# Transformer blocks with gated feed-forwards, three attention kinds and conditional modulation

A Trainium2 kernel in raw Bass, and a series of changes to it. Each change is traced through the code, then its result is given.

The kernel gives each engine its own instruction stream and orders the streams only with semaphores. The sync queue loads weight units into the three-slot ring `raw`; the scalar engine copies each unit into `w_hi` (`hi_ready`), the vector engine writes the remainder into `w_lo` (`lo_ready`), and the tensor engine multiplies from both and counts `unit_done`. `x` is turned into `xT` by transposes through PSUM, and every norm passes squares, sums, roots and scaled tiles between the scalar, tensor and vector engines. The attention stages run as software pipelines whose steps sit between projection units and share the eight banks of `ps`. The GpSimd queue loads the modulation weights, and the final tiles are turned back, after which the sync queue stores them.

## The inputs

The reference program's inputs, by name, type and shape:

~~~text
x: float32 [1, 256, 1024]
norm_ffn1: float32 [1, 1024]
ffn1_gate: float32 [1, 1024, 2816]
ffn1_up: float32 [1, 1024, 2816]
ffn1_down: float32 [1, 2816, 1024]
norm_mix: float32 [1, 1024]
w_in: float32 [1, 1024, 5888]
w_up_a: float32 [1, 256, 1024]
w_up_b: float32 [1, 512, 1024]
w_out: float32 [1, 1024, 1024]
norm_ffn2: float32 [1, 1024]
ffn2_gate: float32 [1, 1024, 2816]
ffn2_up: float32 [1, 1024, 2816]
ffn2_down: float32 [1, 2816, 1024]
norm_final: float32 [1024]
c_2: float32 [1, 1024]
positions_2: int32 [1, 256]
ada_w_2: float32 [2, 1024, 6144]
ada_b_2: float32 [2, 6144]
norm1_g_2: float32 [2, 1024]
norm2_g_2: float32 [2, 1024]
wqkv_a_2: float32 [1, 1024, 1280]
q_norm_a_2: float32 [1, 64]
k_norm_a_2: float32 [1, 64]
sinks_a_2: float32 [1, 16]
wo_a_2: float32 [1, 1024, 1024]
wqkv_b_2: float32 [1, 1024, 3072]
wo_b_2: float32 [1, 1024, 1024]
w_gate_2: float32 [2, 1024, 2816]
w_up_2: float32 [2, 1024, 2816]
w_down_2: float32 [2, 2816, 1024]
~~~

## The kernel

This version passes the check below. Parts that the changes do not touch are left out, as marked.

~~~python
from contextlib import ExitStack
import numpy as np
import concourse.bass as bass
from concourse import mybir
F32 = mybir.dt.float32
F32R = mybir.dt.float32r
I32 = mybir.dt.int32
ALU = mybir.AluOpType
ACT = mybir.ActivationFunctionType
AX = mybir.AxisListType
P = 128
T = 256
D = 1024
C = D // P
HD = 64
F = 2816
PAIRS = F // T
EPS = 1e-6
RING = 3
UNIT = 2048
FFN_UNITS = 3 * PAIRS
SEG = 384
ADA = 1024
ADA_N = 6 * D // ADA
ADA_UNITS = ADA_N * C
MOD_TILES = 16
BIG = 1e33
NEG = -1e30
TWO_PI = 2.0 * np.pi
STAGES = [("ffn0", FFN_UNITS), ("w_in", 23), ("w_up", 3), ("w_out", 4), ("ffn1", FFN_UNITS),
          ("qkv_a", 5), ("wo_a", 4), ("ffn2", FFN_UNITS), ("qkv_b", 12), ("wo_b", 4), ("ffn3", FFN_UNITS)]
BASE, TOTAL = {}, 0
# ... lines 33 to 45 left out
X_BEFORE_NORM = ["init", "ffn0", "w_out", "ffn1", "norm3", "wo_a", "ffn2", "wo_b"]
C_IDENT, C_ONES, C_BLOCK, C_ROT, C_TRI, C_INVF, C_EPS = 0, 128, 256, 384, 512, 640, 641
C_DIST = 644
N_DIST = 4
C_ALL = C_DIST + N_DIST * SEG
# ... lines 51 to 91 left out
STICK_AFTER = [2, 4, 5, 7, 8, 10, 11]
STREAM_BANKS = (0, 7)
W_IN_BANKS = [0, 1, 2] * 3 + [0, 1] + [0] * 11 + [2]
DSA_FIRST = 10
SCORES, TURNED = 2, 5
PV = ((1,), (1, 0))
GQA_STEPS = [(), (), (0,), (1, 2), (3, 4), (5, 6, 7, 8, 9, 10)]
SUM_BANKS, ROT_BANKS = [4, 6, 4, 4, 4], [7, 2, 7, 7, 7]
K_DUP = 10
# ... lines 101 to 111 left out
def program(nc, inp, out):
    with ExitStack() as ctx:
        def sb(name, shape, dt=F32):
            return ctx.enter_context(nc.sbuf_tensor(name, shape, dt))
        def sem(name):
            return ctx.enter_context(nc.semaphore(name))
# ... lines 118 to 159 left out
        ps = ctx.enter_context(nc.psum_tensor("ps", [P, 8, 512], F32))
        ident, ones = const[:, C_IDENT:C_IDENT + P], const[:, C_ONES:C_ONES + P]
        block_ones, rot = const[:, C_BLOCK:C_BLOCK + P], const[:, C_ROT:C_ROT + P]
        tri = const[:, C_TRI:C_TRI + P]
        eps = const[:, C_EPS:C_EPS + 1]
        def qk_tiles(g):
            return slice(8, 9) if g == 0 else slice(2 * g - 2, 2 * g)
        def dist(i):
            return const[:, C_DIST + i * SEG:C_DIST + (i + 1) * SEG]
        w_loaded = [sem(f"w_loaded{i}") for i in range(RING)]
        ada_loaded = [sem(f"ada_loaded{i}") for i in range(3)]
        hi_ready, lo_ready, unit_done = sem("hi_ready"), sem("lo_ready"), sem("unit_done")
        ada_used = sem("ada_used")
        const_in, dist_in, mask2_in = sem("const_in"), sem("dist_in"), sem("mask2_in")
        x_loaded, vec_loaded = sem("x_loaded"), sem("vec_loaded")
        cond_in, sinks_in, pos_in = sem("cond_in"), sem("sinks_in"), sem("pos_in")
        vec_ps, vec_ready, cond_ready = sem("vec_ps"), sem("vec_ready"), sem("cond_ready")
        x_ps, x_new = sem("x_ps"), sem("x_new")
        sq_ready, ss_done, std_ready = sem("sq_ready"), sem("ss_done"), sem("std_ready")
        rstd_ready, t_ready = sem("rstd_ready"), sem("t_ready")
        h_hi, h_lo = sem("h_hi"), sem("h_lo")
        silu_done, hid_done, hidhi_done, hidlo_done = (sem("silu_done"), sem("hid_done"), sem("hidhi_done"),
                                                       sem("hidlo_done"))
        acc_done = sem("acc_done")
        proj_out = sem("proj_out")
        vt_done, v_ready = sem("vt_done"), sem("v_ready")
        mod_ps, mod_sum, mod_done, modg_done = sem("mod_ps"), sem("mod_sum"), sem("mod_done"), sem("modg_done")
        up_done = sem("up_done")
        gates_ready, merge_a, merge_b, merge_m = sem("gates_ready"), sem("merge_a"), sem("merge_b"), sem("merge_m")
        qk_ss, qk_std, qk_rstd, rot_ready = sem("qk_ss"), sem("qk_std"), sem("qk_rstd"), sem("rot_ready")
        qk_rot, qk_sin, qk_cos, k_sum = sem("qk_rot"), sem("qk_sin"), sem("qk_cos"), sem("k_sum")
        qk_done, k_dup = sem("qk_done"), sem("k_dup")
        rope_v, rope_s, rope_a = sem("rope_v"), sem("rope_s"), sem("rope_a")
        out_ps, out_ready, stored = sem("out_ps"), sem("out_ready"), sem("stored")
        A = [{n: sem(f"at{k}_{n}") for n in ("scores", "moved", "max", "nmax", "exp", "sink", "sum", "rcp",
                                             "probs", "turned", "copied", "pv", "out")} for k in (1, 2)]
        S = {n: sem(f"st_{n}") for n in ("z", "zm", "abs", "e", "ln", "sp", "c", "ex", "a", "pv", "out")}
        block = ctx.enter_context(nc.Block())
        def wait(eng, s, n):
            if not isinstance(n, int) or n > 0:
                eng.wait_ge(s, n)
        def ffn_gate(f, p):
            u0 = BASE[f"ffn{f}"]
            return u0 if isinstance(p, int) and p == 0 else p * 3 + (u0 - 1)
        def ffn_down(f, p):
            u0 = BASE[f"ffn{f}"]
            return u0 + FFN_UNITS - 1 if isinstance(p, int) and p == PAIRS - 1 else p * 3 + (u0 + 4)
        def ffn_slots(f, first):
            u0 = BASE[f"ffn{f}"]
            return [(u0 + k) % RING for k in ((0, 1, 2) if first else (2, 3, 4))]
        LOOPED = (PAIRS - 3) // 2
        ADA_PER = 3
        @block.sync
        def _(sp):
            sp.dma_start(x_in[:, :, :], inp["x"].rearrange("(t p) d -> p t d", p=P)).then_inc(x_loaded, 16)
            def load(u, slot, src):
                if isinstance(u, int):
                    wait(sp, lo_ready, u - RING + 1)
                else:
                    sp.wait_ge(lo_ready, u - (RING - 1))
                n = src.shape[1]
                sp.dma_start(raw[:, slot, :].rearrange("p (c n) -> p c n", c=n), src).then_inc(w_loaded[slot], 16)
            def columns(name, first):
                w = inp[name].rearrange("(c p) n -> p c n", p=P)
                return w[:, :, bass.ds(first, T)]
            def rows(name, first):
                w = inp[name].rearrange("(c p) n -> p c n", p=P)
                return w[:, bass.ds(first, 2), :]
            def ffn(f):
                names = ("ffn1_gate", "ffn1_up", "ffn1_down"), ("ffn2_gate", "ffn2_up", "ffn2_down"), \
                    ("w_gate_0", "w_up_0", "w_down_0"), ("w_gate_1", "w_up_1", "w_down_1")
                gate, up, down = names[f]
                def pair(p, first=False):
                    g, u, d = ffn_slots(f, first)
                    load(ffn_gate(f, p), g, columns(gate, p * T))
                    load(ffn_gate(f, p) + 1, u, columns(up, p * T))
                    if not first:
                        load(ffn_down(f, p - 1), d, rows(down, (p - 1) * 2))
                pair(0, True)
                pair(1)
                with sp.Fori(0, LOOPED) as i:
                    pair(i * 2 + 2)
                    pair(i * 2 + 3)
                pair(PAIRS - 1)
                load(ffn_down(f, PAIRS - 1), ffn_down(f, PAIRS - 1) % RING, rows(down, (PAIRS - 1) * 2))
# ... lines 245 to 257 left out
            run("w_out", "w_out", 0, 4)
            sp.wait_ge(merge_m, 4)
            sp.dma_start(pos_i[:, :], inp["positions"].partition_broadcast(P)).then_inc(pos_in, 16)
            ffn(1)
            sp.wait_ge(A[0]["moved"], 8)
            sp.dma_start(const[:, C_DIST:C_DIST + 2 * SEG], inp["masks"]).then_inc(mask2_in, 16)
            for n in range(5):
                u = BASE["qkv_a"] + n
# ... lines 266 to 273 left out
            for t in range(2):
                sp.wait_ge(out_ready, 2 * (t + 1))
                sp.dma_start(out[t * P:(t + 1) * P, :], out_sb[:, t, :]).then_inc(stored, 16)
            sp.wait_ge(stored, 32)
        @block.gpsimd
        def _(pool):
            for layer in range(2):
                w = inp[f"ada_w_{layer}"].rearrange("(p k) n -> p (k n)", p=P)
                for s in range(3):
                    n = ADA_UNITS * layer + s
                    if n >= 3:
                        pool.wait_ge(ada_used, n - 2)
                    pool.dma_start(ada_raw[:, s, :], w[:, s * ADA:(s + 1) * ADA]).then_inc(ada_loaded[s], 16)
                with pool.Fori(1, ADA_UNITS // 3) as i:
                    for s in range(3):
                        pool.wait_ge(ada_used, i * 3 + (ADA_UNITS * layer + s - 2))
                        pool.dma_start(ada_raw[:, s, :], w[:, bass.ds(i * (3 * ADA) + s * ADA, ADA)]) \
                            .then_inc(ada_loaded[s], 16)
        @block.scalar
        def _(act):
            act.dma_start(const[:, 0:C_DIST], inp["const"][:, 0:C_DIST]).then_inc(const_in, 16)
            act.dma_start(vec_in[0:66, 0, :], inp["gains"]).then_inc(vec_loaded, 16)
            act.dma_start(vec_in[0:96, 1, :], inp["ada_b"].rearrange("(a b) -> a b", b=P)).then_inc(vec_loaded, 16)
            act.dma_start(cond[:, :], inp["c"].rearrange("(p k) -> p k", k=C)).then_inc(cond_in, 16)
            act.dma_start(const[:, C_DIST:], inp["const"][:, C_DIST:]).then_inc(dist_in, 16)
            act.dma_start(sinks[:, :], inp["sinks"].partition_broadcast(P)).then_inc(sinks_in, 16)
            def hi(u, slot, base=None):
                if isinstance(u, int):
                    if u >= TOTAL:
                        return
                    act.wait_ge(w_loaded[slot], 16 * (u // RING + 1))
                    wait(act, unit_done, u - RING + 1)
                else:
                    i, per, first = base
                    act.wait_ge(w_loaded[slot], i * (16 * per // RING) + 16 * (first // RING + 1))
                    act.wait_ge(unit_done, u - (RING - 1))
                act.activation(w_hi[:, slot, :], raw[:, slot, :], ACT.Copy).then_inc(hi_ready, 1)
            def ffn(f):
                def pair(p, par, loop=None):
                    first = loop is None and p == 0
                    g, u, d = ffn_slots(f, first)
                    ug = ffn_gate(f, p)
                    def ahead(k, slot):
                        if loop is None:
                            hi(ug + k + RING, (ug + k) % RING)
                        else:
                            i, q = loop
                            hi(ug + (k + RING), slot, (i, 6, ffn_gate(f, q) + k + RING))
                    act.wait_ge(unit_done, ug + 1)
                    if loop is not None or p >= 2:
                        act.wait_ge(hid_done, p + (f * PAIRS - 1))
                    act.activation(silu_g[:, par, :], ps[:, par, :], ACT.Silu).then_inc(silu_done, 1)
                    ahead(0, g)
                    act.wait_ge(hid_done, p + (f * PAIRS + 1))
                    if loop is not None or p >= 2:
                        act.wait_ge(unit_done, ffn_down(f, p - 2) + 1)
                    act.activation(hid_hi[:, par, :], hid[:, par, :], ACT.Copy).then_inc(hidhi_done, 1)
                    ahead(1, u)
                    if not first:
                        ahead(2, d)
                pair(0, 0)
                pair(1, 1)
                with act.Fori(0, LOOPED) as i:
                    pair(i * 2 + 2, 0, (i, 2))
                    pair(i * 2 + 3, 1, (i, 3))
                if f == 1:
                    sincos()
                pair(PAIRS - 1, 0)
            def sqrt_table():
                act.activation(eps_root[:, :], eps, ACT.Sqrt)
            def squares(n, i):
                act.wait_ge(x_new, X_AFTER[X_BEFORE_NORM[n]] - (6 - 2 * i if n >= 4 else 3 - i))
                act.activation(tmp[:, 2 * i:2 * i + 2, :], xT[:, 2 * i:2 * i + 2, :], ACT.Square).then_inc(sq_ready, 1)
            def norm(n, shift=None, in_place=False, squared=0, then=None):
                for i in range(squared, 4):
                    squares(n, i)
                if squared < 4:
                    sqrt_table()
                act.wait_ge(ss_done, n + 1)
                act.activation(std[:, :], ps[:, 0, 0:T], ACT.Sqrt, bias=eps, scale=1.0 / D).then_inc(std_ready, 1)
                if in_place:
                    return
                base, t0 = H_BASE[f"norm{n}"], 8 * (n - (n > 3))
                for c in range(C):
                    act.wait_ge(t_ready, t0 + c + 1)
                    if shift is None:
                        act.activation(h_hi_t[:, c, :], tmp[:, c, :], ACT.Copy).then_inc(h_hi, 1)
                    else:
                        act.activation(h_hi_t[:, c, :], tmp[:, c, :], ACT.Identity, bias=shift[:, c:c + 1]) \
                            .then_inc(h_hi, 1)
                if then is not None:
                    hi(then + RING, then % RING)
# ... lines 366 to 375 left out
            def attention(k, jobs):
# ... lines 377 to 404 left out
                def copy_y(j):
# ... lines 406 to 411 left out
                    i.then_inc(a["out"], 1)
                def step(t):
                    if 0 <= t - 2 < len(jobs):
                        copy_probs(t - 2)
                    if t < len(jobs):
                        exps(t)
                    if t >= 3:
                        copy_y(t - 3)
                return step
            def stick():
# ... lines 422 to 433 left out
                def copy_y(j):
# ... lines 435 to 437 left out
                    i.then_inc(S["out"], 1)
                def step(t):
                    if t < 8:
                        log_sum(t)
                    if 0 <= t - 3 < 8:
                        copy_y(t - 3)
# ... lines 444 to 463 left out
            def sincos():
                act.wait_ge(rope_v, 7)
                act.activation(rope[:, 1, :], rope[:, 3, :], ACT.Sin).then_inc(rope_a, 1)
                act.activation(rope[:, 0, :], rope[:, 4, :], ACT.Sin).then_inc(rope_a, 1)
            def qk_root(g):
                act.wait_ge(qk_ss, g + 1)
                if g == 0:
                    act.activation(qk_sq[:, 9, :], ps[:, SUM_BANKS[g], 0:T], ACT.Sqrt, bias=eps, scale=1.0 / HD) \
                        .then_inc(qk_std, 1)
                else:
                    act.activation(q_rstd[:, :, 4 * g - 4:4 * g], ps[:, SUM_BANKS[g], 0:8].rearrange(
                        "p (t h) -> p t h", t=2), ACT.Sqrt, bias=eps, scale=1.0 / HD).then_inc(qk_std, 1)
            def duplicate_k():
                act.wait_ge(qk_done, 1)
                for kv in range(2):
                    for half in range(2):
                        i = act.activation(qkv[half * HD:half * HD + HD, K_DUP + kv, :],
                                           qkv[kv * HD:kv * HD + HD, 8, :], ACT.Copy)
                i.then_inc(k_dup, 1)
            def project(stage, n):
                for j in range(4):
                    u = BASE[stage] + j
                    if j < 3:
                        hi(u + RING, u % RING)
                    squares(n, j)
                sqrt_table()
            act.wait_ge(const_in, 16)
            for i in range(4):
                squares(0, i)
            sqrt_table()
            for u in range(2):
                hi(u, u)
            norm(0, squared=4, then=-1)
            act.wait_ge(cond_in, 16)
            act.activation(cond[:, :], cond[:, :], ACT.Silu).then_inc(cond_ready, 1)
            ffn(0)
            norm(1, then=BASE["w_in"] - 1)
            for j in range(3):
                copy_out("w_in", j, j)
            with act.Fori(0, 2) as i:
                for s in range(3):
                    u0 = BASE["w_in"] + 3 + s
                    act.wait_ge(unit_done, i * 3 + (u0 + 1))
                    act.activation(qkv[:, bass.ds(i * 6 + (2 * (3 + s)), 2), :],
                                   ps[:, s, :].rearrange("p (c n) -> p c n", c=2), ACT.Copy).then_inc(proj_out, 1)
                    hi(i * 3 + (u0 + RING), u0 % RING, (i, 3, u0 + RING))
            step = attention(0, attention_jobs_1())
            for n in range(9, 23):
                u = BASE["w_in"] + n
# ... lines 513 to 523 left out
            for c in range(C):
                act.wait_ge(merge_m, c // 2 + 1)
                act.activation(h_hi_t[:, c, :], qkv[:, 30 + c, :], ACT.Copy).then_inc(h_hi, 1)
            hi(BASE["w_up"] + 2 + RING, (BASE["w_up"] + 2) % RING)
            project("w_out", 2)
            norm(2, squared=4, then=BASE["ffn1"] - 1)
            ffn(1)
            norm(3, in_place=True)
            norm(4, shift=mod[:, 0, 0:8], then=BASE["qkv_a"] - 1)
            step = attention(1, attention_jobs_2())
            for n in range(6):
                if n < 5:
                    u = BASE["qkv_a"] + n
                    act.wait_ge(unit_done, u + 1)
                    two = ps[:, n % 2, :].rearrange("p (c n) -> p c n", c=2)
                    t = qk_tiles(n)
                    act.activation(qk_sq[:, t, :], two[:, 0:t.stop - t.start, :], ACT.Square)
                    act.activation(qkv[:, t.start:t.start + 2, :], two, ACT.Copy).then_inc(proj_out, 1)
                    if n < 2:
                        hi(u + RING, u % RING)
                if n == 1:
                    qk_root(0)
                for t in GQA_STEPS[n]:
                    step(t)
                    if t == 7:
                        hi(u + RING, u % RING)
                    for c in (range(3) if t == 5 else (t - 3,) if t > 5 else ()):
                        act.wait_ge(A[1]["out"], c + 1)
                        act.activation(h_hi_t[:, c, :], qkv[:, c, :], ACT.Copy).then_inc(h_hi, 1)
                if 1 <= n < 5:
                    qk_root(n)
                if n == 1:
                    duplicate_k()
                if 2 <= n < 4:
                    hi(u + RING, u % RING)
            project("wo_a", 5)
            norm(5, shift=mod[:, 0, 24:32], squared=4, then=BASE["ffn2"] - 1)
            ffn(2)
            norm(6, shift=mod[:, 1, 0:8], then=BASE["qkv_b"] - 1)
            stick()
            project("wo_b", 7)
            norm(7, shift=mod[:, 1, 24:32], squared=4, then=BASE["ffn3"] - 1)
            ffn(3)
        @block.vector
        def _(dve):
            V = nc.vector
            def lo(u, slot):
                if isinstance(u, int):
                    if u >= TOTAL:
                        return
                dve.wait_ge(hi_ready, u + 1)
                V.tensor_tensor(w_lo[:, slot, :], raw[:, slot, :], w_hi[:, slot, :].bitcast(F32), ALU.subtract) \
                    .then_inc(lo_ready, 1)
# ... lines 577 to 649 left out
            def gated_add(c, bank, gate):
                V.scalar_tensor_tensor(xT[:, c, :], ps[:, bank, (c % 2) * T:(c % 2 + 1) * T], gate, xT[:, c, :],
                                       ALU.mult, ALU.add).then_inc(x_new, 1)
            def norm(n, gain, shift=None, in_place=False, then=None):
                dve.wait_ge(std_ready, n + 1)
                V.reciprocal(rstd[:, :], std[:, :]).then_inc(rstd_ready, 1)
                dve.wait_ge(rstd_ready, n + 1)
                dve.wait_ge(x_new, X_AFTER[X_BEFORE_NORM[n]])
                def scaled(c):
                    i = V.scalar_tensor_tensor((xT if in_place else tmp)[:, c, :], xT[:, c, :], gain[:, c:c + 1],
                                               rstd[:, :], ALU.mult, ALU.mult)
                    i.then_inc(x_new if in_place else t_ready, 1)
                if in_place:
                    for c in range(C):
                        scaled(c)
                    return
                scaled(0)
                scaled(1)
                for c in range(C):
                    if c + 2 < C:
                        scaled(c + 2)
                    dve.wait_ge(h_hi, H_BASE[f"norm{n}"] + c + 1)
                    V.scalar_tensor_tensor(h_lo_t[:, c, :], tmp[:, c, :], 0.0 if shift is None else shift[:, c:c + 1],
                                           h_hi_t[:, c, :].bitcast(F32), ALU.add, ALU.subtract).then_inc(h_lo, 1)
                if then is not None:
                    lo(then + RING, then % RING)
            def split_lo(name, src, n, tiles=None):
                for c in range(n) if tiles is None else tiles:
                    dve.wait_ge(h_hi, H_BASE[name] + c + 1)
                    h = y_tile(n, c)
                    V.tensor_tensor(h_lo_t[:, h, :], src(c), h_hi_t[:, h, :].bitcast(F32), ALU.subtract) \
                        .then_inc(h_lo, 1)
            def mod_part(layer, j):
# ... lines 683 to 688 left out
                bias = ada_bT[:, 48 * layer + MOD_TILES * j:48 * layer + MOD_TILES * (j + 1)]
                V.tensor_tensor(mod[:, layer, part], mod[:, layer, part], bias, ALU.add).then_inc(mod_done, 1)
            def gains(layer, which, gain):
                dve.wait_ge(mod_done, 3 * layer + 2 * which + 1)
# ... lines 693 to 695 left out
            def turned_values(count, tile, bank):
                dve.wait_ge(vt_done, count + 1)
                V.tensor_copy(qkv[:, tile:tile + 2, :], ps[:, bank, :].rearrange("p (c n) -> p c n", c=2)) \
                    .then_inc(v_ready, 1)
            def attention(k, jobs):
                a = A[k]
# ... lines 702 to 744 left out
                def back(j):
# ... lines 746 to 749 left out
                    if k == 1:
                        V.tensor_tensor(stat[:, b, 8:12], stat[:, b, 8:12], stat[:, b, 12:16], ALU.add) \
                            .then_inc(a["sum"], 1)
                        dve.wait_ge(a["sum"], j + 1)
                    V.reciprocal(stat[:, b, 0:4:step], stat[:, b, 8:12:step]).then_inc(a["rcp"], 1)
                    dve.wait_ge(a["rcp"], j + 1)
                    if joint:
# ... lines 757 to 766 left out
            def merge():
# ... lines 768 to 796 left out
                lo(BASE["w_up"] + 2 + RING, (BASE["w_up"] + 2) % RING)
            def angles():
                magic = 1.5 * 2.0 ** 23
                c1 = 6.28125
# ... lines 801 to 830 left out
                chain(V.tensor_scalar(rope[:, 4, :], rope[:, 2, :], -1.0, float(np.pi / 2), ALU.mult, ALU.add))
            def qk_rope(g):
                t = qk_tiles(g)
                n = t.stop - t.start
                gain = vec_t[:, 65:66] if g == 0 else vec_t[:, 64:65]
                dve.wait_ge(rope_a, 2)
                cos = rope[:, 0:1, :].broadcast_to([P, n, T])
                sin = rope[:, 1:2, :].broadcast_to([P, n, T])
                dve.wait_ge(qk_rot, g + 1)
                V.tensor_tensor(qk_sq[:, t, :], ps[:, ROT_BANKS[g], 0:n * T].rearrange("p (c n) -> p c n", c=n), sin,
                                ALU.mult).then_inc(qk_sin, 1)
                V.scalar_tensor_tensor(qkv[:, t, :], qkv[:, t, :], gain, cos, ALU.mult, ALU.mult).then_inc(qk_cos, 1)
                dve.wait_ge(qk_std, g + 1)
                root = qk_sq[:, 9, :] if g == 0 else q_rstd[:, :, 4 * g - 4:4 * g]
                V.reciprocal(root, root).then_inc(qk_rstd, 1)
                dve.wait_ge(qk_sin, g + 1)
                dve.wait_ge(qk_cos, g + 1)
                i = V.tensor_tensor(qkv[:, t, :], qkv[:, t, :], qk_sq[:, t, :], ALU.add)
                if g == 0:
                    i.then_inc(k_sum, 1)
                    dve.wait_ge(k_sum, 1)
                    dve.wait_ge(qk_rstd, 1)
                    i = V.tensor_tensor(qkv[:, 8, :], qkv[:, 8, :], qk_sq[:, 9, :], ALU.mult)
                i.then_inc(qk_done, 1)
            def stick():
# ... lines 856 to 863 left out
                def softplus(j):
                    dve.wait_ge(S["ln"], j + 1)
                    V.scalar_tensor_tensor(sp_buf[:, j % 2], z_buf[:, j % 4], 0.0, sp_buf[:, j % 2],
                                           ALU.max, ALU.add).then_inc(S["sp"], 1)
                def exponent(j):
                    dve.wait_ge(S["c"], j + 1)
                    V.tensor_tensor(z_buf[:, j % 4], z_buf[:, j % 4], ps[:, 3:5, 0:SEG], ALU.subtract) \
                        .then_inc(S["ex"], 1)
                def step(t):
                    if 0 <= t - 2 < 8:
                        exponent(t - 2)
                    if 0 <= t - 1 < 8:
                        softplus(t - 1)
                    if t < 8:
                        masked(t)
                for n in range(12):
                    u = BASE["qkv_b"] + n
                    if n in STICK_AFTER:
                        step(STICK_AFTER.index(n))
                    lo(u + RING, u % RING)
                    if n in (4, 7, 10):
                        turned_values(6 + n // 3 - 1, 16 + 2 * (n // 3 - 1), 6)
                turned_values(6 + 3, 22, 6)
                for t in range(len(STICK_AFTER), 11):
                    step(t)
                    split_lo("y3", lambda c: qkv[:, c, :], 8, range(5) if t == 8 else (t - 4,) if t > 8 else ())
                split_lo("y3", lambda c: qkv[:, c, :], 8, (7,))
            for b in range(4):
                dve.wait_ge(x_ps, b + 1)
                V.tensor_copy(xT[:, 2 * b:2 * b + 2, :], ps[:, b, :].rearrange("p (c n) -> p c n", c=2)) \
                    .then_inc(x_new, 1)
            lo(0, 0)
            dve.wait_ge(vec_ps, 1)
            V.tensor_copy(vec_t[:, :], ps[:, 4, 0:66]).then_inc(vec_ready, 1)
            V.tensor_copy(ada_bT[:, :], ps[:, 4, P:P + 96]).then_inc(vec_ready, 1)
            dve.wait_ge(vec_ready, 2)
            norm(0, vec_t[:, 0:8])
            for u in range(1, RING):
                lo(u, u)
            dve.wait_ge(cond_ready, 1)
            ffn(0)
            norm(1, vec_t[:, 8:16], then=BASE["w_in"] - 1)
            for j in range(3):
                lo(BASE["w_in"] + j + RING, (BASE["w_in"] + j) % RING)
                for m in (30 + 2 * j, 31 + 2 * j):
                    ada(m, m % 3, m % ADA_N, m // ADA_N)
            with dve.Fori(0, 2) as i:
                for s in range(3):
                    lo(i * 3 + (BASE["w_in"] + 3 + s + RING), (BASE["w_in"] + s) % RING)
                    for e in range(2):
                        m = 36 + 2 * s + e
                        ada(i * 6 + m, m % 3, m % ADA_N, i + m // ADA_N, loop=(i, m))
# ... lines 916 to 932 left out
            for j in range(4):
                u = BASE["w_out"] + j
                dve.wait_ge(unit_done, u + 1)
                V.tensor_tensor(xT[:, 2 * j:2 * j + 2, :], xT[:, 2 * j:2 * j + 2, :],
                                ps[:, j, :].rearrange("p (c n) -> p c n", c=2), ALU.add).then_inc(x_new, 1)
                if j < 3:
                    lo(u + RING, u % RING)
                    mod_part(0, j)
            norm(2, vec_t[:, 16:24], then=BASE["ffn1"] - 1)
            gains(0, 0, vec_t[:, 32:40])
            gains(0, 1, vec_t[:, 48:56])
            ffn(1)
            norm(3, vec_t[:, 24:32], in_place=True)
            dve.wait_ge(modg_done, 2)
            norm(4, mod_g[:, 0, 0, :], shift=mod[:, 0, 0:8], then=BASE["qkv_a"] - 1)
            dve.wait_ge(sinks_in, 16)
            dve.wait_ge(mask2_in, 16)
            front, back = attention(1, attention_jobs_2())
            for n in range(6):
                u = BASE["qkv_a"] + min(n, 4)
                if n < 2:
                    lo(u + RING, u % RING)
                if n == 1:
                    qk_rope(0)
                    dve.wait_ge(vt_done, 6)
                    V.tensor_copy(qkv[:, 9, :], ps[:, 5, 0:T]).then_inc(v_ready, 1)
                for t in GQA_STEPS[n]:
                    if t < 8:
                        front(t)
                    if 0 <= t - 1 < 8:
                        back(t - 1)
                    if t == 8:
                        lo(u + RING, u % RING)
                    split_lo("y2", lambda c: qkv[:, c, :], 8, range(3) if t == 6 else (t - 4,) if t > 6 else ())
                if 1 <= n < 5:
                    qk_rope(n)
                if 2 <= n < 4:
                    lo(u + RING, u % RING)
            split_lo("y2", lambda c: qkv[:, c, :], 8, (7,))
            for j in range(4):
                u = BASE["wo_a"] + j
                dve.wait_ge(unit_done, u + 1)
                for c in (2 * j, 2 * j + 1):
                    gated_add(c, 4 + j, mod[:, 0, 16 + c:17 + c])
                if j < 3:
                    lo(u + RING, u % RING)
            norm(5, mod_g[:, 0, 1, :], shift=mod[:, 0, 24:32], then=BASE["ffn2"] - 1)
            ffn(2)
            dve.wait_ge(modg_done, 3)
            norm(6, mod_g[:, 1, 0, :], shift=mod[:, 1, 0:8], then=BASE["qkv_b"] - 1)
            mod_part(1, 1)
            stick()
            dve.wait_ge(mod_done, 5)
            for j in range(4):
                u = BASE["wo_b"] + j
                dve.wait_ge(unit_done, u + 1)
                for c in (2 * j, 2 * j + 1):
                    gated_add(c, j, mod[:, 1, 16 + c:17 + c])
                if j < 3:
                    lo(u + RING, u % RING)
                if j == 0:
                    mod_part(1, 2)
                    gains(1, 1, vec_t[:, 56:64])
            dve.wait_ge(modg_done, 4)
            norm(7, mod_g[:, 1, 1, :], shift=mod[:, 1, 24:32], then=BASE["ffn3"] - 1)
            ffn(3)
            for b in range(4):
# ... lines 1000 to 1002 left out
        def _(pe):
            TE = nc.tensor
# ... lines 1005 to 1026 left out
            def ffn(f, h_base):
# ... lines 1028 to 1054 left out
                for b in range(4):
# ... lines 1056 to 1060 left out
                    i.then_inc(acc_done if b < 3 else unit_done, 1)
            def norm(n):
                for i in range(4):
                    pe.wait_ge(sq_ready, 4 * n + i + 1)
                    for c in (2 * i, 2 * i + 1):
                        m = TE.matmul(ps[:, 0, 0:T], ones, tmp[:, c, :], start=(c == 0), stop=(c == C - 1))
                m.then_inc(ss_done, 1)
            def values(tiles, bank):
                for k in range(0, len(tiles), 2):
                    for e, t in enumerate(tiles[k:k + 2]):
                        for jt in range(2):
                            m = TE.transpose(ps[:, bank + k // 2, e * T + jt * P:e * T + jt * P + P],
                                             qkv[:, t, jt * P:(jt + 1) * P], ident)
                    m.then_inc(vt_done, 1)
# ... lines 1075 to 1084 left out
            def attention(k, jobs):
                a = A[k]
                def scores(j):
# ... lines 1088 to 1090 left out
                        pe.wait_ge(qk_done, 2 + j // 2)
                        pe.wait_ge(k_dup, 1)
                    wait(pe, a["moved"], j)
                    for s, (q, kt, _, rows_, _, _, _, _) in enumerate(jobs[j][1]):
                        TE.matmul(ps[:, SCORES + s, 0:P], qkv[rows_, q, 0:P], qkv[rows_, kt, 0:P], start=True,
                                  stop=True, skip_group_check=True)
                        m = TE.matmul(ps[:, SCORES + s, P:SEG], qkv[rows_, q, P:T], qkv[rows_, kt, :], start=True,
                                      stop=True, skip_group_check=True)
                    m.then_inc(a["scores"], 1)
                def turn(j):
                    b = j % 3
                    pe.wait_ge(a["probs"], j + 1)
                    wait(pe, a["copied"], j)
                    for s in range(len(jobs[j][1])):
                        for blk in range(3):
                            m = TE.transpose(ps[:, TURNED + s, blk * P:(blk + 1) * P],
                                             soft[:, b, s, blk * P:(blk + 1) * P], ident)
                    m.then_inc(a["turned"], 1)
                def pv(j):
                    joint, segs, _ = jobs[j]
                    pe.wait_ge(v_ready, 6 if k == 1 else 3 if j < 4 else 5)
                    pe.wait_ge(a["copied"], j + 1)
                    wait(pe, a["out"], j + 1 - len(PV[k]))
                    if k == 1 and j < 2:
                        pe.wait_ge(proj_out, 28)
                    bank = PV[k][j % len(PV[k])]
                    for s, seg in enumerate(segs):
                        at_, v = 0 if joint else s * T, seg[2]
                        TE.matmul(ps[:, bank, at_:at_ + T], qkv[:, v, 0:P], probT[:, s, 0:T],
# ... lines 1120 to 1122 left out
                    m.then_inc(a["pv"], 1)
                def step(t):
                    if t < len(jobs):
                        scores(t)
                    if 0 <= t - 3 < len(jobs):
                        pv(t - 3)
                    if 0 <= t - 2 < len(jobs):
                        turn(t - 2)
# ... lines 1131 to 1152 left out
            def stick():
# ... lines 1154 to 1163 left out
                def c(j):
                    pe.wait_ge(S["sp"], j + 1)
                    wait(pe, S["ex"], j)
                    for s in range(2):
# ... lines 1168 to 1172 left out
                def pv(j):
                    pe.wait_ge(S["a"], j + 1)
                    pe.wait_ge(v_ready, 6 + j // 2 + 1)
                    wait(pe, S["out"], j)
                    for s in range(2):
# ... lines 1178 to 1182 left out
                def turn_v(g):
                    pe.wait_ge(proj_out, 28 + 3 * g + 3)
                    wait(pe, v_ready, 6 + g)
                    values([16 + 2 * g, 17 + 2 * g], 6)
                def step(t):
                    if t < 8:
                        z(t)
                    if 0 <= t - 1 < 8:
                        c(t - 1)
                    if 0 <= t - 3 < 8:
                        pv(t - 3)
                for n in range(12):
                    u = BASE["qkv_b"] + n
                    if n == 1:
                        pe.wait_ge(mod_sum, 5)
                    if n >= 2:
                        pe.wait_ge(proj_out, 28 + n - 1)
                    pair_unit(u, u % RING, STREAM_BANKS[n % 2], H_BASE["norm6"] if n == 0 else None)
                    if n in STICK_AFTER:
                        step(STICK_AFTER.index(n))
                    if n in (4, 7, 10):
                        turn_v(n // 3 - 1)
                turn_v(3)
                for t in range(len(STICK_AFTER), 11):
                    step(t)
            pe.wait_ge(const_in, 16)
            pe.wait_ge(x_loaded, 16)
            for c in range(C):
                for t in range(2):
                    m = TE.transpose(ps[:, c // 2, (c % 2) * T + t * P:(c % 2) * T + (t + 1) * P],
                                     x_in[:, t, c * P:(c + 1) * P], ident)
                if c % 2:
                    m.then_inc(x_ps, 1)
            norm(0)
            pe.wait_ge(vec_loaded, 16 * 2)
            TE.transpose(ps[:, 4, 0:66], vec_in[0:66, 0, :], ident[0:66, 0:66])
            TE.transpose(ps[:, 4, P:P + 96], vec_in[0:96, 1, :], ident[0:96, 0:96]).then_inc(vec_ps, 1)
            ffn(0, H_BASE["norm0"])
            norm(1)
            for j in range(3):
                u = BASE["w_in"] + j
                pair_unit(u, u % RING, j, H_BASE["norm1"] if j == 0 else None)
            with pe.Fori(0, 2) as i:
                for s in range(3):
                    u0 = BASE["w_in"] + 3 + s
                    pe.wait_ge(proj_out, i * 3 + (s + 1))
                    pair_unit(i * 3 + u0, u0 % RING, s)
            step = attention(0, attention_jobs_1())
            for n in range(9, 23):
                u = BASE["w_in"] + n
# ... lines 1233 to 1235 left out
                    pe.wait_ge(A[0]["moved"], 8)
                pair_unit(u, u % RING, W_IN_BANKS[n])
                if DSA_FIRST <= n < DSA_FIRST + 11:
                    step(n - DSA_FIRST)
                if n == 9:
                    pe.wait_ge(proj_out, 9)
                    values([12, 13, 14, 15, 16, 17], 5)
                if n in (15, 16):
                    pe.wait_ge(proj_out, n - 1)
                    if n == 16:
                        pe.wait_ge(v_ready, 4)
                    values([2 * n - 4, 2 * n - 3], SCORES + 2)
                if n == 10:
                    pe.wait_ge(v_ready, 3)
            for j in range(3):
                u = BASE["w_up"] + j
                first = (0, 2, 4)[j]
                pe.wait_ge(h_lo, H_BASE["y1"] + first + 2)
                if j == 1:
                    pe.wait_ge(proj_out, 23)
                if j < 2:
                    rows_unit(u, u % RING, 4 if j == 0 else 0, lambda k: h_hi_t[:, first + k, :],
                              lambda k: h_lo_t[:, first + k, :], True, j == 0)
                    continue
                pe.wait_ge(lo_ready, u + 1)
                for b in range(4):
                    for k in range(2):
                        for n in (2 * b, 2 * b + 1):
                            i = three(ps[:, b, (n % 2) * T:(n % 2 + 1) * T], u % RING,
                                      slice(k * D + n * P, k * D + n * P + P), h_hi_t[:, y_tile(6, first + k), :],
                                      h_lo_t[:, y_tile(6, first + k), :], False, k == 1)
                    i.then_inc(up_done if b < 3 else unit_done, 1)
            for j in range(4):
                u = BASE["w_out"] + j
                pair_unit(u, u % RING, j, H_BASE["merged"] if j == 0 else None)
                if j < 3:
                    mod_part(0, j)
            norm(2)
            ffn(1, H_BASE["norm2"])
            norm(3)
            norm(4)
            step = attention(1, attention_jobs_2())
            for n in range(6):
                if n < 5:
                    u = BASE["qkv_a"] + n
                    if n >= 2:
                        pe.wait_ge(proj_out, 23 + n - 1)
                    pair_unit(u, u % RING, n % 2, H_BASE["norm4"] if n == 0 else None)
                if n == 1:
                    qk_products(0)
                    values([9], 5)
                if n == 4:
                    pe.wait_ge(proj_out, 23 + 4)
                for t in GQA_STEPS[n]:
                    step(t)
                if 1 <= n < 5:
                    qk_products(n)
            for j in range(4):
                u = BASE["wo_a"] + j
                pair_unit(u, u % RING, 4 + j, H_BASE["y2"] if j == 0 else None)
            norm(5)
            ffn(2, H_BASE["norm5"])
            pe.wait_ge(mod_sum, 4)
            norm(6)
            mod_part(1, 1)
            stick()
            for j in range(4):
                u = BASE["wo_b"] + j
                pair_unit(u, u % RING, j, H_BASE["y3"] if j == 0 else None)
                if j == 0:
                    mod_part(1, 2)
            norm(7)
            ffn(3, H_BASE["norm7"])
            pe.wait_ge(x_new, X_AFTER["ffn3"])
# ... lines 1310 to 1315 left out
def kernel(**inputs):
# ... lines 1317 to 1337 left out
    inp = {name: nc.dram_tensor(f"in_{name}", a.shape, mybir.dt.from_np(a.dtype), kind="ExternalInput").ap()
           for name, a in arrays.items()}
    out = nc.dram_tensor("out_x", (T, D), F32, kind="ExternalOutput").ap()
# ... lines 1341 to 1344 left out
~~~

## The check

Each version is built for the chip and then run in the instruction-level simulator with its race detector on. The run must end, and the outputs must be finite and agree with the reference within bounds. A version can fail by a data race (a PSUM bank conflict among them), a semaphore race, a deadlock, NaN or inf, wrong values, a read of memory that it has not written, or a refusal by the build. The simulator fills memory that was never written with NaN and refuses most reads of bytes that still belong to an earlier tile.

## Change 1, to the kernel above

~~~diff
--- before.py
+++ after.py
@@ -896,11 +896,11 @@
             dve.wait_ge(vec_ps, 1)
             V.tensor_copy(vec_t[:, :], ps[:, 4, 0:66]).then_inc(vec_ready, 1)
             V.tensor_copy(ada_bT[:, :], ps[:, 4, P:P + 96]).then_inc(vec_ready, 1)
+            for u in range(RING):
+                lo(u, u)
             dve.wait_ge(vec_ready, 2)
+            dve.wait_ge(cond_ready, 1)
             norm(0, vec_t[:, 0:8])
-            for u in range(1, RING):
-                lo(u, u)
-            dve.wait_ge(cond_ready, 1)
             ffn(0)
             norm(1, vec_t[:, 8:16], then=BASE["w_in"] - 1)
             for j in range(3):
@@ -945,12 +945,13 @@
             norm(3, vec_t[:, 24:32], in_place=True)
             dve.wait_ge(modg_done, 2)
             norm(4, mod_g[:, 0, 0, :], shift=mod[:, 0, 0:8], then=BASE["qkv_a"] - 1)
+            angles()
             dve.wait_ge(sinks_in, 16)
             dve.wait_ge(mask2_in, 16)
             front, back = attention(1, attention_jobs_2())
             for n in range(6):
-                u = BASE["qkv_a"] + min(n, 4)
-                if n < 2:
+                if n < 5:
+                    u = BASE["qkv_a"] + n
                     lo(u + RING, u % RING)
                 if n == 1:
                     qk_rope(0)
~~~

The change runs `lo` for all `RING` units and waits for `cond_ready` before `norm(0)` on the vector engine, adds an `angles()` call after `norm(4)`, and calls `lo` at the top of every `qkv_a` unit. Two things are to be checked: whether the scalar engine can raise `hi_ready` to 3 and `cond_ready` without `t_ready` from `norm(0)`, and whether `lo` increments `lo_ready` exactly once per unit.

On the scalar queue `for u in range(2)` with `hi(u, u)` brings `hi_ready` to 2. Then `norm(0, squared=4, then=-1)` waits for `t_ready` 1 to 8, and only afterwards come `hi(2, 2)` and the `Silu` that raises `cond_ready`. `t_ready` comes from `scaled` in the vector engine's `norm(0, ...)`, now queued behind `lo(2, 2)`, which waits for `hi_ready` 3. That is a circle, but the vector queue meets another fault two calls earlier.

The old `lo(0, 0)` above `dve.wait_ge(vec_ps, 1)` remains, and `range(RING)` starts at 0, so unit 0 is split twice. (In `qkv_a`, the `lo` calls at `n` of 2, 3 and 4 are also repeated, much later.) The first call makes `lo_ready` 1. Unit 3, the second `ffn1_up` block, waits for 3 - 3 + 1 = 1, so its DMA may refill `raw[:, 0, :]`, taking `w_loaded[0]` to 32. The second `lo(0, 0)` waits for `hi_ready` 1, and `hi(0, 0)` covers `w_loaded[0]` only to 16. Its read of slot 0 is unordered against that write: a data race.

Verdict: it fails with a data race.

Result: the version failed with a data race.

~~~text
RaceCondition: Single-core race (core 0)
READ(raw) without proper synchronization with prior op WRITE(raw) that updates w_loaded0 to 32, but this READ only waited on w_loaded0 >= 16. The prior op is SDMA packets on HWDGE queue of SP (qSPDynamicHW) engines 0,1,2,3,4,5,6,7,8,9,10,11,12,13,14,15 (#4 on engine 0).
Prior Instruction I-76 :  SP DMACopy wait:S[lo_ready]>=1 out=[dt.float32@raw_set:[[6144, 128], [256, 8], [1, 256]]] in=[dt.float32@in_ffn1_up_set+256:[[2816, 128], [360448, 8], [1, 256]]] queue=qSPDynamicHW mode=Copy oob_is_err=True cce_op=AluOpType.bypass single_packet=False ant_dge_precooked=True  update:S[w_loaded0]+=16
[cut]
~~~

## Change 2, to the kernel above

~~~diff
--- before.py
+++ after.py
@@ -171,7 +171,7 @@
         hi_ready, lo_ready, unit_done = sem("hi_ready"), sem("lo_ready"), sem("unit_done")
         ada_used = sem("ada_used")
         const_in, dist_in, mask2_in = sem("const_in"), sem("dist_in"), sem("mask2_in")
-        x_loaded, vec_loaded = sem("x_loaded"), sem("vec_loaded")
+        x_loaded, vec_loaded = [sem(f"x_loaded{i}") for i in range(2)], sem("vec_loaded")
         cond_in, sinks_in, pos_in = sem("cond_in"), sem("sinks_in"), sem("pos_in")
         vec_ps, vec_ready, cond_ready = sem("vec_ps"), sem("vec_ready"), sem("cond_ready")
         x_ps, x_new = sem("x_ps"), sem("x_new")
@@ -211,7 +211,9 @@
         ADA_PER = 3
         @block.sync
         def _(sp):
-            sp.dma_start(x_in[:, :, :], inp["x"].rearrange("(t p) d -> p t d", p=P)).then_inc(x_loaded, 16)
+            for h, half in enumerate((slice(0, D // 2), slice(D // 2, D))):
+                sp.dma_start(x_in[:, :, half], inp["x"].rearrange("(t p) d -> p t d", p=P)[:, :, half]) \
+                    .then_inc(x_loaded[h], 16)
             def load(u, slot, src):
                 if isinstance(u, int):
                     wait(sp, lo_ready, u - RING + 1)
@@ -543,16 +545,17 @@
                         hi(u + RING, u % RING)
                 if n == 1:
                     qk_root(0)
-                for t in GQA_STEPS[n]:
+                for k, t in enumerate(GQA_STEPS[n]):
                     step(t)
+                    if k == 0 and n < 5:
+                        qk_root(n)
                     if t == 7:
                         hi(u + RING, u % RING)
                     for c in (range(3) if t == 5 else (t - 3,) if t > 5 else ()):
                         act.wait_ge(A[1]["out"], c + 1)
                         act.activation(h_hi_t[:, c, :], qkv[:, c, :], ACT.Copy).then_inc(h_hi, 1)
-                if 1 <= n < 5:
-                    qk_root(n)
                 if n == 1:
+                    qk_root(1)
                     duplicate_k()
                 if 2 <= n < 4:
                     hi(u + RING, u % RING)
@@ -956,16 +959,18 @@
                     qk_rope(0)
                     dve.wait_ge(vt_done, 6)
                     V.tensor_copy(qkv[:, 9, :], ps[:, 5, 0:T]).then_inc(v_ready, 1)
-                for t in GQA_STEPS[n]:
+                if n == 1:
+                    qk_rope(1)
+                for k, t in enumerate(GQA_STEPS[n]):
                     if t < 8:
                         front(t)
                     if 0 <= t - 1 < 8:
                         back(t - 1)
+                    if k == 0 and n < 5:
+                        qk_rope(n)
                     if t == 8:
                         lo(u + RING, u % RING)
                     split_lo("y2", lambda c: qkv[:, c, :], 8, range(3) if t == 6 else (t - 4,) if t > 6 else ())
-                if 1 <= n < 5:
-                    qk_rope(n)
                 if 2 <= n < 4:
                     lo(u + RING, u % RING)
             split_lo("y2", lambda c: qkv[:, c, :], 8, (7,))
@@ -979,8 +984,9 @@
             norm(5, mod_g[:, 0, 1, :], shift=mod[:, 0, 24:32], then=BASE["ffn2"] - 1)
             ffn(2)
             dve.wait_ge(modg_done, 3)
-            norm(6, mod_g[:, 1, 0, :], shift=mod[:, 1, 0:8], then=BASE["qkv_b"] - 1)
+            norm(6, mod_g[:, 1, 0, :], shift=mod[:, 1, 0:8])
             mod_part(1, 1)
+            lo(BASE["qkv_b"] - 1 + RING, (BASE["qkv_b"] - 1) % RING)
             stick()
             dve.wait_ge(mod_done, 5)
             for j in range(4):
@@ -1100,6 +1106,8 @@
                 def turn(j):
                     b = j % 3
                     pe.wait_ge(a["probs"], j + 1)
+                    if k == 0 and j == 0:
+                        pe.wait_ge(v_ready, 3)
                     wait(pe, a["copied"], j)
                     for s in range(len(jobs[j][1])):
                         for blk in range(3):
@@ -1206,8 +1214,9 @@
                 for t in range(len(STICK_AFTER), 11):
                     step(t)
             pe.wait_ge(const_in, 16)
-            pe.wait_ge(x_loaded, 16)
             for c in range(C):
+                if c % (C // 2) == 0:
+                    pe.wait_ge(x_loaded[c // (C // 2)], 16)
                 for t in range(2):
                     m = TE.transpose(ps[:, c // 2, (c % 2) * T + t * P:(c % 2) * T + (t + 1) * P],
                                      x_in[:, t, c * P:(c + 1) * P], ident)
~~~

The change loads `x_in` in halves with separate semaphores, moves `qk_root` and `qk_rope` behind each unit's first attention step, delays one `lo` past `mod_part(1, 1)`, and adds a `v_ready` wait in `turn`. Two things are to be checked: whether the tensor engine reaches `qk_products(n)` without needing work now queued behind `qk_root` or `qk_rope`, and whether each `x_in` transpose follows its half's full load.

`GQA_STEPS` gives two steps to units 3 and 4, (1, 2) and (3, 4), so only there do the root and rope move: ahead of steps 2 and 4. The tensor queue still issues both steps before `qk_products(n)`. Its step 2 waits for `moved` 2, `qk_done` 3 and `probs` 1; `front(1)`, `exps(1)`, `back(0)` and `qk_rope(2)` all stand ahead of `qk_root(3)` and `qk_rope(3)`. Step 4 waits for `moved` 4, `qk_done` 4, `copied` 2, `probs` 3 and `proj_out` 28; `front(3)`, `exps(3)`, `copy_probs(1)`, `back(2)`, `qk_rope(3)` and unit 4's copy all stand ahead of `qk_root(4)` and `qk_rope(4)`. No circle forms.

Columns 0 to 511 are read by `c` 0 to 3, and 512 to 1023 by `c` 4 to 7. The waits at `c` 0 and 4 each name a semaphore that one DMA raises, and the Trainium skill's DMA page says the full 16 means all data landed.

The delayed `lo` still precedes those of `stick()`, and the tensor queue runs its `mod_part(1, 1)` before any `qkv_b` unit. The wait in `turn`, first reached at unit 12, repeats the one after unit 10.

Verdict: it passes the check.

Result: the version passed the check.

## Change 3, to the kernel above

~~~diff
--- before.py
+++ after.py
@@ -171,7 +171,7 @@
         hi_ready, lo_ready, unit_done = sem("hi_ready"), sem("lo_ready"), sem("unit_done")
         ada_used = sem("ada_used")
         const_in, dist_in, mask2_in = sem("const_in"), sem("dist_in"), sem("mask2_in")
-        x_loaded, vec_loaded = sem("x_loaded"), sem("vec_loaded")
+        x_loaded, vec_loaded = [sem(f"x_loaded{i}") for i in range(2)], sem("vec_loaded")
         cond_in, sinks_in, pos_in = sem("cond_in"), sem("sinks_in"), sem("pos_in")
         vec_ps, vec_ready, cond_ready = sem("vec_ps"), sem("vec_ready"), sem("cond_ready")
         x_ps, x_new = sem("x_ps"), sem("x_new")
@@ -211,7 +211,9 @@
         ADA_PER = 3
         @block.sync
         def _(sp):
-            sp.dma_start(x_in[:, :, :], inp["x"].rearrange("(t p) d -> p t d", p=P)).then_inc(x_loaded, 16)
+            for h, half in enumerate((slice(0, D // 2), slice(D // 2, D))):
+                sp.dma_start(x_in[:, :, half], inp["x"].rearrange("(t p) d -> p t d", p=P)[:, :, half]) \
+                    .then_inc(x_loaded[h], 16)
             def load(u, slot, src):
                 if isinstance(u, int):
                     wait(sp, lo_ready, u - RING + 1)
@@ -491,9 +493,10 @@
             for i in range(4):
                 squares(0, i)
             sqrt_table()
-            for u in range(2):
+            hi(0, 0)
+            norm(0, squared=4)
+            for u in range(1, RING):
                 hi(u, u)
-            norm(0, squared=4, then=-1)
             act.wait_ge(cond_in, 16)
             act.activation(cond[:, :], cond[:, :], ACT.Silu).then_inc(cond_ready, 1)
             ffn(0)
@@ -979,8 +982,9 @@
             norm(5, mod_g[:, 0, 1, :], shift=mod[:, 0, 24:32], then=BASE["ffn2"] - 1)
             ffn(2)
             dve.wait_ge(modg_done, 3)
-            norm(6, mod_g[:, 1, 0, :], shift=mod[:, 1, 0:8], then=BASE["qkv_b"] - 1)
+            norm(6, mod_g[:, 1, 0, :], shift=mod[:, 1, 0:8])
             mod_part(1, 1)
+            lo(BASE["qkv_b"] - 1 + RING, (BASE["qkv_b"] - 1) % RING)
             stick()
             dve.wait_ge(mod_done, 5)
             for j in range(4):
@@ -1100,6 +1104,8 @@
                 def turn(j):
                     b = j % 3
                     pe.wait_ge(a["probs"], j + 1)
+                    if k == 0 and j == 0:
+                        pe.wait_ge(v_ready, 3)
                     wait(pe, a["copied"], j)
                     for s in range(len(jobs[j][1])):
                         for blk in range(3):
@@ -1206,8 +1212,9 @@
                 for t in range(len(STICK_AFTER), 11):
                     step(t)
             pe.wait_ge(const_in, 16)
-            pe.wait_ge(x_loaded, 16)
             for c in range(C):
+                if c % (C // 2) == 0:
+                    pe.wait_ge(x_loaded[c // (C // 2)], 16)
                 for t in range(2):
                     m = TE.transpose(ps[:, c // 2, (c % 2) * T + t * P:(c % 2) * T + (t + 1) * P],
                                      x_in[:, t, c * P:(c + 1) * P], ident)
@@ -1245,8 +1252,6 @@
                     if n == 16:
                         pe.wait_ge(v_ready, 4)
                     values([2 * n - 4, 2 * n - 3], SCORES + 2)
-                if n == 10:
-                    pe.wait_ge(v_ready, 3)
             for j in range(3):
                 u = BASE["w_up"] + j
                 first = (0, 2, 4)[j]
~~~

The change loads `x_in` in halves on separate semaphores, runs `hi` for units 1 and 2 after `norm(0)`, delays one `lo` past `mod_part(1, 1)`, and moves a `v_ready` wait into `turn`. Two things are to be checked: whether `norm(0)` completes on the scalar and vector engines with only unit 0 split, and whether the banks filled by `values` are copied out before the tensor engine overwrites them.

The scalar queue issues `hi(0, 0)` before `norm(0, squared=4)`, so the vector engine's `lo(0, 0)` gets its `hi_ready` 1. The tensor engine's `norm(0)` needs `sq_ready` 4, from squares issued earlier, and the transposes after it need `vec_loaded`; the tensor queue raises `ss_done` and `vec_ps` before any weight unit. In the norm the scalar and vector engines exchange only `std_ready`, `t_ready` and `h_hi`, with `scaled` running two tiles ahead. `hi` for units 1 and 2 follows, which is what `lo(1, 1)` and `lo(2, 2)` await, and `cond_ready` comes after.

At `n == 9`, `values` fills banks 5, 6 and 7. `W_IN_BANKS` puts units 10 to 12 in banks 1, 0 and 0. `turn` writes `TURNED + s` within eight banks, so `s` is at most 2 and `scores`, at `SCORES + s`, stays at or below bank 4. `turn(0)`, in step 2 at unit 12, is thus the first overwriter. Only three `vt_done` increments precede it, so its wait for `v_ready` 3 means three finished copies.

The delayed `lo` still precedes `stick()`, the tensor queue runs its `mod_part(1, 1)` before any `qkv_b` unit, and each `x_in` half has its own semaphore.

Verdict: it passes the check.

Result: the version passed the check.
